# A change to a kernel

A Trainium2 kernel in raw Bass. Each change is traced through the code before it is run; then its result is given, and at the end why.

## The inputs

From the reference program:

~~~python
D_MODEL = 2048
BATCH = 1
SEQ = 256
DEPTH = 2
DEC_BATCH = 8
DEC_SEQ = 8
PAST_LEN = 2048
PAGE_SIZE = 128
N_MIXERS = 2
N_POOL_LAYERS = (DEPTH + 1) // 2
N_MLSTM_LAYERS = DEPTH // 2
POOL_WINDOWS = (2, 4, 8, 16)
N_POOL_GROUPS = len(POOL_WINDOWS)
POOL_GROUP_DIM = D_MODEL // N_POOL_GROUPS
POOL_BUF = max(POOL_WINDOWS) - 1
MLSTM_HEADS = 4
QK_DIM = D_MODEL // 2
V_DIM = D_MODEL
QK_HEAD_DIM = QK_DIM // MLSTM_HEADS
V_HEAD_DIM = V_DIM // MLSTM_HEADS
MLSTM_IN_DIM = 2 * QK_DIM + 2 * V_DIM + 2 * MLSTM_HEADS
CHUNK = 64
GATE_CAP = 15.0
D_FF = 4 * D_MODEL
EPS = 1e-6
kernel_name = "hybrid_pool_mlstm_decoder_step"
_drawn_inputs = setup_inputs
def setup_inputs(seed: int = 0) -> dict:
    key = jax.random.key(seed)
    ks = jax.random.split(key, 20)
    nrm = jax.random.normal
    f32 = jnp.float32
    b_i = 0.1 * nrm(ks[10], (N_MLSTM_LAYERS, MLSTM_HEADS), f32)
    b_f = jnp.linspace(3.0, 6.0, MLSTM_HEADS, dtype=f32)[None, :] + 0.1 * nrm(ks[11], (N_MLSTM_LAYERS, MLSTM_HEADS), f32)
    return {
        "x_prompt": nrm(ks[0], (BATCH, SEQ, D_MODEL), f32),
        "x_sample": nrm(ks[1], (DEC_BATCH, DEC_SEQ, D_MODEL), f32),
        "state_pool": nrm(ks[2], (N_POOL_LAYERS, DEC_BATCH, POOL_BUF, D_MODEL), f32),
        "state_mlstm_C": 0.05 * nrm(ks[3], (N_MLSTM_LAYERS, DEC_BATCH, MLSTM_HEADS, QK_HEAD_DIM, V_HEAD_DIM), f32),
        "state_mlstm_n": 0.1 * nrm(ks[4], (N_MLSTM_LAYERS, DEC_BATCH, MLSTM_HEADS, QK_HEAD_DIM), f32),
        "state_mlstm_m": nrm(ks[5], (N_MLSTM_LAYERS, DEC_BATCH, MLSTM_HEADS), f32),
        "norm_mix": 1.0 + 0.02 * nrm(ks[6], (DEPTH, D_MODEL), f32),
        "norm_ffn": 1.0 + 0.02 * nrm(ks[7], (DEPTH, D_MODEL), f32),
        "norm_final": 1.0 + 0.02 * nrm(ks[8], (D_MODEL,), f32),
        "pool_w": nrm(ks[9], (N_POOL_LAYERS, N_POOL_GROUPS, POOL_GROUP_DIM, POOL_GROUP_DIM), f32) * POOL_GROUP_DIM ** -0.5,
        "pool_scale": 1.0 + 0.02 * nrm(ks[12], (N_POOL_LAYERS, D_MODEL), f32),
        "mlstm_w_in": nrm(ks[13], (N_MLSTM_LAYERS, D_MODEL, MLSTM_IN_DIM), f32) * D_MODEL ** -0.5,
        "mlstm_b_gate": jnp.concatenate([b_i, b_f], axis=-1),
        "mlstm_head_norm": 1.0 + 0.02 * nrm(ks[14], (N_MLSTM_LAYERS, V_DIM), f32),
        "mlstm_w_out": nrm(ks[15], (N_MLSTM_LAYERS, V_DIM, D_MODEL), f32) * V_DIM ** -0.5,
        "ffn_w_up": nrm(ks[16], (DEPTH, D_MODEL, D_FF), f32) * D_MODEL ** -0.5,
        "ffn_w_down": nrm(ks[17], (DEPTH, D_FF, D_MODEL), f32) * D_FF ** -0.5,
    }
def setup_inputs(seed=0):
    import zlib
    import numpy as np
    out = dict(_drawn_inputs(seed))
    spreads = {}
    factors = {}
    for name, (base, spread) in spreads.items():
        noise = np.random.default_rng([zlib.crc32(name.encode()), seed]).standard_normal(out[name].shape)
        drawn = base * np.exp(spread * noise) if base else spread * noise
        out[name] = __import__('jax').numpy.asarray(drawn.astype(out[name].dtype))
    for name, factor in factors.items():
        out[name] = (out[name] * factor).astype(out[name].dtype)
    return out
~~~

## The kernel

This version passes the check below. Parts that the changes do not touch are left out, as marked.

~~~python
from contextlib import ExitStack
import numpy as np
import concourse.bass as bass
from concourse import mybir
F32 = mybir.dt.float32
F32R = mybir.dt.float32r
ACT = mybir.ActivationFunctionType
ALU = mybir.AluOpType
P = 128
D = 2048
KT = D // P
TP, NSEQ, TS = 256, 8, 8
NS = NSEQ * TS
T = TP + NS
TT = 3
ROWS = (P, P, NS)
EPS = 1e-6
RING = 4
CK = 2
NC = 512
MT = NC // P
CH = KT // CK
LEAD = 3
GROUPS = 4
PAD = 15
B0, B1, BS, BP = 0, P + 16, 2 * P + 16, 2 * P + 16 + NS
B_ALL = BP + NS
# ... lines 28 to 32 left out
D_FF = 4 * D
SLICES = D_FF // D
# ... lines 35 to 38 left out
def chunk_no(s, c):
    return s * CH + (2 * GROUPS + c)
def used(s, c):
    return s * (CH + MT - 1) + (5 * GROUPS + (c + 1 if c < CH - 1 else CH + MT - 1))
def tile_done(s, m):
    return s * (CH + MT - 1) + (5 * GROUPS + CH + m)
# ... lines 45 to 54 left out
def tiles_out(s, m):
    return s * MT + (MT * GROUPS + m + 1)
def fill_list():
    prep = lambda h: [("turn", h, t) for t in range(TT)] + [("rows", h, 0), ("score", h, 0)]
# ... lines 59 to 80 left out
def bc(ap, shape):
    return ap.unsqueeze(1).broadcast_to(shape)
def build(nc, A, O):
    with ExitStack() as ctx:
# ... lines 85 to 89 left out
        def sem(name):
            return ctx.enter_context(nc.semaphore(name))
        hT = sb("hT", [P, KT, T])
        w_raw = sb("w_raw", [P, RING, CK, NC])
        w_hi = sb("w_hi", [P, RING, CK, NC], F32R)
        w_lo = sb("w_lo", [P, RING, CK, NC], F32R)
        ident = sb("ident", [P, P])
# ... lines 97 to 99 left out
        seqmask = sb("seqmask", [P, TT, 1 + NSEQ])
# ... lines 101 to 107 left out
        xcol = sb("xcol", [P, 4])
        rcol = sb("rcol", [P, 4])
# ... lines 110 to 112 left out
        with ExitStack() as r:
            xrow = sb("xrow", [P, TT, D], F32, r)
            gain = sb("gain", [P, D], F32, r)
# ... lines 116 to 123 left out
        with ExitStack() as r:
            band = sb("band", [P, GROUPS, B_ALL], F32, r)
            srow = sb("srow", [P, D], F32, r)
            junk = sb("junk", [P, D], F32, r)
            u = sb("u", [P, TT, D], F32, r)
        with ExitStack() as r:
# ... lines 130 to 133 left out
            with ExitStack() as r2:
                scan_p = [head_rows(f"scan_p{i}", [P + TP], r2) for i in range(2)]
                scan_s = [head_rows(f"scan_s{i}", [NSEQ, 4 + TS], r2) for i in range(2)]
# ... lines 137 to 144 left out
            yrow = sb("yrow", [P, TT, D], F32, r)
        with ExitStack() as r:
# ... lines 147 to 158 left out
            qwm = sb("qwm", [P, 2, NSEQ * (NS + TS)], F32, r)
# ... lines 160 to 162 left out
            nrow = gates_n[0:1 + NSEQ, 0:HEADS * DK]
            gates = gates_n[GP:GP + HEADS, :]
            cols = sb("cols", [P, 6, HEADS], F32, r)
            dect = sb("dect", [1 + NSEQ, HEADS], F32, r)
        rden, r2b, hss = (rv, rden_odd), sqt, acc
# ... lines 168 to 175 stand in the diff
        c_in = [sem(f"c_in{i}") for i in range(3)]
        c_out = [sem(f"c_out{i}") for i in range(3)]
        pool_out = sem("pool_out")
        outs = sem("outs")
        y_out = sem("y_out")
        consts = sem("consts")
        w_hi_ok = sem("w_hi_ok")
        w_lo_ok = sem("w_lo_ok")
        gemm = sem("gemm")
        evicted = sem("evicted")
# ... lines 186 to 192 stand in the diff
        dve = sem("dve_chain")
        pool_c = sem("pool_chain")
        act_c = sem("act_chain")
        vec_turned = sem("vec_turned")
# ... lines 197 to 248 left out
        w_up = [A["ffn_w_up"][i].rearrange("(c t p) n -> c p t n", t=CK, p=P) for i in range(2)]
        w_down = [A["ffn_w_down"][i].rearrange("(s c t p) n -> s c p t n", c=CH, t=CK, p=P) for i in range(2)]
        w_qkvo = A["mlstm_w_in"][0].rearrange("(c t p) n -> c p t n", t=CK, p=P)
        w_out = A["mlstm_w_out"][0].rearrange("(c t p) n -> c p t n", t=CK, p=P)
        w_pool = A["pool_w"][0].rearrange("g (c t p) n -> g c p t n", t=CK, p=P)
        w_gate = A["mlstm_w_in"][0].rearrange("(k p) n -> p k n", p=P)[:, :, 2 * HEADS * DK + 2 * D:]
        c_dram = A["state_mlstm_C"][0].rearrange("b h (t p) n -> b h p t n", p=P)
# ... lines 256 to 259 left out
        def tok(t):
            return slice(t * P, t * P + ROWS[t])
# ... lines 262 to 269 left out
        def seqs(row, a=0):
            return row[:, a + TP:a + T].rearrange("h (b t) -> h b t", t=TS)
        def scan(eng, link, op):
            for n in range(8):
                w, a, b = 1 << n, scan_p[n % 2], scan_p[1 - n % 2]
                link(eng.tensor_tensor(b[:, P:], a[:, P:], a[:, P - w:P + TP - w], op))
            for n in range(3):
                w, a, b = 1 << n, scan_s[n % 2], scan_s[1 - n % 2]
                link(eng.tensor_tensor(b[:, :, 4:], a[:, :, 4:], a[:, :, 4 - w:4 + TS - w], op))
# ... lines 279 to 289 stand in the diff
                src = src.rearrange("(k p) -> k p", p=P) if len(src.shape) == 1 else src.rearrange("l (k p) -> (l k) p", p=P)
                sp.dma_start(vrow[at:at + src.shape[0], :], src).then_inc(vecs_in, 16)
            def load(s, c, src):
                sp.wait_ge(w_lo_ok, chunk_no(s, c) - RING + 1)
                sp.dma_start(w_raw[:, c % RING], src).then_inc(w_in[c % RING], 16)
            def state_load(h, b):
                if b > 1:
                    sp.wait_ge(c_out[c_slot(b)], 16 * (c_stores(h, b) - 1))
                elif h:
                    sp.wait_ge(c_out[c_slot(b)], 16 * c_stores(h - 1, b + 6))
                sp.dma_start(cst[:, c_slot(b)], c_dram[b, h]).then_inc(c_in[c_slot(b)], 16)
            def state_store(h, b):
                if b == "prompt":
                    sp.wait_ge(drained, FILL["updp", h, 0])
                    sp.wait_ge(drained_a, ACT_FILL["updp", h, 0])
                    sp.dma_start(c_new_p[h], cst[:, 0]).then_inc(c_out[0], 16)
                else:
                    sp.wait_ge(drained, FILL["upd", h, b])
                    sp.dma_start(c_new[b, h], cst[:, c_slot(b)]).then_inc(c_out[c_slot(b)], 16)
            for g in range(GROUPS):
                for c in range(2):
                    n = 2 * g + c
                    if n >= RING:
                        sp.wait_ge(w_lo_ok, n - RING + 1)
                    sp.dma_start(w_raw[:, n % RING], w_pool[g, c]).then_inc(w_in[n % RING], 16)
                if g == 2:
                    sp.wait_ge(u_ok, TT * GROUPS)
                    sp.dma_start(O["pool_prompt"][0, 0], u[P - PAD:P, 1, :]).then_inc(pool_out, 16)
                    for b in range(NSEQ):
                        sp.dma_start(O["pool_sample"][0, b, PAD - TS:, :], u[b * TS:(b + 1) * TS, 2, :]).then_inc(pool_out, 16)
                    sp.dma_start(O["pool_sample"][0, :, 0:PAD - TS, :], A["state_pool"][0, :, TS:PAD, :]).then_inc(pool_out, 16)
            def ffn(layer, s0):
                with sp.Fori(0, SLICES) as sl:
                    with sp.Fori(0, MT) as j:
                        for c in range(CH):
                            load(s0 + sl * 8 + j, c, w_up[layer][c][:, :, bass.ds(sl * D + j * NC, NC)])
                    with sp.Fori(0, MT) as j:
                        for c in range(CH):
                            load(s0 + 4 + sl * 8 + j, c, w_down[layer][sl, c][:, :, bass.ds(j * NC, NC)])
            ffn(0, S_FFN0)
            with sp.Fori(0, 8) as j:
                for c in range(CH):
                    load(S_QKV + j, c, w_qkvo[c][:, :, bass.ds(j * NC, NC)])
            sp.wait_ge(op_lo_ok, 2 * KT)
            sp.wait_ge(a_lo_ok, SLICES * KT)
            for b in range(2):
                state_load(0, b)
            for q in range(HEADS + 1):
                for c in range(CH):
                    if q < HEADS:
                        load(S_O + q, c, w_qkvo[c][:, :, (8 + q) * NC:(9 + q) * NC])
                    else:
                        load(S_OUT, c, w_out[c][:, :, 0:NC])
# ... lines 343 to 352 left out
            with sp.Fori(1, MT) as j:
                for c in range(CH):
                    load(S_OUT + j, c, w_out[c][:, :, bass.ds(j * NC, NC)])
            ffn(1, S_FFN1)
            for n, halves in enumerate(zip(ACT_HALVES, DVE_HALVES)):
                for done, (t, half) in zip((y_done_a, y_done_d), halves):
                    sp.wait_ge(done, n + 1)
                    y = O["y_prompt"][0, t * P:(t + 1) * P, :] if t < 2 else O["y_sample"].rearrange("b t d -> (b t) d")
                    cut = slice(half * D // 2, (half + 1) * D // 2)
                    sp.dma_start(y[:, cut], yrow[0:ROWS[t], t, cut]).then_inc(y_out, 16)
            for i in range(3):
                sp.wait_ge(c_out[i], 16 * 3 * HEADS)
            sp.wait_ge(pool_out, 16 * (2 + NSEQ))
            sp.wait_ge(outs, 16 * 4)
            sp.wait_ge(y_out, 16 * 2 * TT)
        @block.gpsimd
        def _(pool):
            n_chain = [0]
            def link(ins):
                n_chain[0] += 1
                ins.then_inc(pool_c, 1)
                pool.wait_ge(pool_c, n_chain[0])
# ... lines 375 to 406 stand in the diff
            link(pool.memset(causal_s[:, :], 0.0))
            select(causal_s[:, :], [[1, NS]], -1, fill=NEG)
            select(causal_s[:, :].rearrange("p (b t) -> p b t", t=TS), [[-TS, NSEQ], [0, TS]], 1, fill=NEG)
            link(pool.memset(seqmask[:, :, :], 0.0))
            link(pool.memset(seqmask[:, 0:2, 0:1], 1.0))
            link(pool.memset(seqmask[:, 2, 1:], 1.0))
            for at in (0, NS):
                select(seqmask[at:at + NS, 2, 1:], [[-TS, NSEQ]], 1)
                select(seqmask[at:at + NS, 2, 1:], [[TS, NSEQ]], -1, base=TS - 1)
            link(pool.memset(sel[:, :, :], 0.0))
            select(sel[:, :, :], [[-1, HEADS], [0, P]], 1, op=ALU.not_equal, fill=1.0)
            with nc.allow_non_contiguous_dma("a few values"):
                pool.dma_start(bgate[:, :], A["mlstm_b_gate"][0].rearrange("(g h) -> h g", h=HEADS)).then_inc(small_in, 16)
                pool.dma_start(m0[:, :], A["state_mlstm_m"][0].rearrange("b h -> h b")).then_inc(small_in, 16)
            def squares(j, base, tiles=KT):
                if j:
                    pool.wait_ge(r_inv, 2 * j)
                link(pool.memset(acc[:, :], 0.0))
                for k in range(tiles):
                    pool.wait_ge(evicted, base + k + 1)
                    pool.tensor_tensor(sqt[:, :], hT[:, k, :], hT[:, k, :], ALU.mult).then_inc(sq_ok, 1)
                    pool.wait_ge(sq_ok, KT * j + k + 1)
                    pool.tensor_tensor(acc[:, :], acc[:, :], sqt[:, :], ALU.add).then_inc(ssq_ok, 1)
# ... lines 430 to 436 left out
            def hidden_tiles(first, s, k0):
                for m in range(MT):
# ... lines 439 to 441 left out
                    pool.tensor_tensor(sq[:, m % 2], relu[:, m], relu[:, m], ALU.mult).then_inc(a_sq_ok, 1)
                    pool.wait_ge(a_sq_ok, first + m + 1)
                    pool.wait_ge(a_hi_ok, first + m + 1)
                    pool.tensor_tensor(lo, sq[:, m % 2:m % 2 + 1], hi.bitcast(F32), ALU.subtract).then_inc(a_lo_ok, 1)
# ... lines 446 to 454 left out
            for n, at in enumerate((GP, 64)):
                pool.tensor_tensor(gw_lo[:, :, at:at + HEADS], gw_raw[:, :, n * HEADS:(n + 1) * HEADS],
                                   gw_hi[:, :, at:at + HEADS].bitcast(F32), ALU.subtract).then_inc(gw_lo_ok, 1)
            squares(1, MT * GROUPS + MT * (S_QKV - MT))
# ... lines 459 to 462 left out
            pool.dma_start(nrow[1:, :], A["state_mlstm_n"][0].rearrange("b h d -> b (h d)")).then_inc(small_in, 16)
            pool.wait_ge(tanh_ok, 4)
            scan(pool, link, ALU.add)
            link(pool.tensor_copy(nbrow[:, 0:TP], scan_p[0][:, P:]))
            link(pool.tensor_copy(seqs(nbrow), scan_s[1][:, :, 4:]))
            link(pool.tensor_scalar(grow[:, :], grow[:, :], CAP, None, ALU.mult))
            link(pool.tensor_tensor(grow[:, :], grow[:, :], nbrow[:, :], ALU.add))
# ... lines 470 to 475 left out
            m0b = m0[:, :].unsqueeze(2).broadcast_to([HEADS, NSEQ, TS])
            last_s = seqs(mrow)[:, :, TS - 1]
            last_p = mrow[:, TP - 1:TP]
            link(pool.memset(gates[:, R_DEC:R_WK], 0.0))
            link(pool.tensor_scalar(gates[:, R_NEGM:R_E], mrow[:, :], -1.0, None, ALU.mult))
            link(pool.tensor_tensor(gates[:, R_E:R_WI], nbrow[:, :], mrow[:, :], ALU.subtract))
            link(pool.tensor_tensor(gates[:, R_WI:R_DEC].rearrange("h (b t) -> h b t", t=TS), m0b, seqs(mrow), ALU.subtract))
            link(pool.tensor_scalar(gates[:, R_DEC:R_DEC + 1], last_p, -1.0, None, ALU.mult))
            link(pool.tensor_tensor(gates[:, R_DEC + 1:R_DEC + 1 + NSEQ], m0[:, :], last_s, ALU.subtract))
            link(pool.tensor_tensor(gates[:, R_WK:R_WK + TP], grow[:, 0:TP], last_p.broadcast_to([HEADS, TP]), ALU.subtract))
            link(pool.tensor_tensor(seqs(gates, R_WK), seqs(grow),
                                    last_s.unsqueeze(2).broadcast_to([HEADS, NSEQ, TS]), ALU.subtract))
            link(pool.tensor_tensor(mnew[:, 0:1], last_p, nbrow[:, TP - 1:TP], ALU.subtract))
            link(pool.tensor_tensor(mnew[:, 1:], last_s, seqs(nbrow)[:, :, TS - 1], ALU.subtract))
# ... lines 490 to 495 left out
            def weigh_keys(h):
                pool.wait_ge(drained, FILL["turn", h, 2])
                kp, ks = kvp[:, :, DV:], kvs[:, h % 2, DV:]
                pool.tensor_tensor(kp, kp, cols[:, 1:4:2, h].unsqueeze(2).broadcast_to([P, 2, DK]),
                                   ALU.mult).then_inc(kw_ok, 1)
                pool.tensor_scalar(ks, ks, cols[:, 5, h:h + 1], None, ALU.mult).then_inc(kw_ok, 1)
            def head_squares(h):
                pool.wait_ge(att_s, h + 1)
                s4 = qkv[:, sq_block(h):sq_block(h) + 4, :]
                link(pool.tensor_tensor(s4, att(h), att(h), ALU.mult))
                link(pool.tensor_tensor(s4[:, 0:2], s4[:, 0:2], s4[:, 2:4], ALU.add))
                if h:
                    pool.wait_ge(x3_filled, X3_USES[f"ms{h - 1}"])
                pool.tensor_tensor(hss[:, :], s4[:, 0], s4[:, 1], ALU.add).then_inc(hss_ok, 1)
# ... lines 510 to 522 left out
            squares(2, MT * GROUPS + MT * S_OUT)
            ffn(1, S_FFN1)
            squares(3, MT * GROUPS + MT * (S_END - MT), KT - MT)
        @block.scalar
        def _(act):
# ... lines 528 to 536 left out
            def slab(s, after=None, mid=None, last=False):
# ... lines 538 to 541 left out
                    elif not last:
                        split(s + 1, c - CH)
                    if mid and i in mid:
                        mid[i]()
                for m in range(MT):
# ... lines 547 to 553 stand in the diff
                act.wait_ge(consts, 1)
                if t:
                    act.wait_ge(x_sq, t)
                act.activation(junk[0:ROWS[t], :], xrow[0:ROWS[t], t, :], ACT.Square,
# ... lines 558 to 568 stand in the diff
                act.activation(op_hi[:, k, :], hT[:, k, :], ACT.Copy, scale=scale).then_inc(op_hi_ok, 1)
            def d_hi(g):
                for i in range(MT):
                    act.wait_ge(d_ok, MT * g + i + 1)
                    act.activation(a_hi[:, MT * g + i, :], X[i][:, 0:T], ACT.Copy).then_inc(d_hi_ok, 1)
# ... lines 574 to 576 left out
            act.wait_ge(u_ok, TT * GROUPS)
            for g in range(GROUPS):
                for n in (2 * g + LEAD, 2 * g + LEAD + 1):
                    split_pool(n) if n < 8 else split(0, n - 8)
                if g + 2 < GROUPS:
# ... lines 582 to 595 left out
            def ffn(layer, s0, rj):
                f0 = KT * SLICES * layer
                slab(s0, hidden(s0, f0, 0), {6: lambda: root(rj, Rb[:, :], rv[:, :])})
# ... lines 599 to 611 left out
            for j in range(MT):
                s = S_QKV - MT + j
                slab(s, norm_op(s, 1, V_MIX + KT))
                if j == 0:
                    act.wait_ge(small_in, 48)
                    act.wait_ge(gw_lo_ok, 2)
                    for n, at in enumerate((GP, 64)):
                        act.activation(gw_hi[:, :, at:at + HEADS], gw_raw[:, :, n * HEADS:(n + 1) * HEADS],
                                       ACT.Copy).then_inc(gw_hi_ok, 1)
            slab(S_QKV, None, {6: lambda: root(2, Rb[:, :], rv[:, :])})
# ... lines 622 to 628 left out
            act.activation(scan_s[0][:, :, 4:], gz[:, 1, TP:].rearrange("h (b t) -> h b t", t=TS), ACT.Ln,
# ... lines 630 to 634 left out
            def prep(h, i):
                p = h % 2
                if i < TT:
# ... lines 638 to 640 left out
                elif i == TT:
# ... lines 642 to 646 left out
            slab(S_QKV + 7, None, {i + 1: (lambda i=i: prep(0, i)) for i in range(TT + 1)})
            def root2(h):
                act.wait_ge(r2_inv, h + 1)
                act.activation(r2b[:, :], r2b[:, :], ACT.Sqrt).then_inc(r2_ok, 1)
# ... lines 651 to 658 left out
            for h in range(HEADS):
# ... lines 660 to 665 left out
                for c in range(CH):
# ... lines 667 to 675 left out
                    if h + 1 < HEADS and 1 <= c <= TT + 1:
# ... lines 677 to 704 left out
            def keep(j):
                act.wait_ge(y_turned, j + 1)
                act.activation(yrow[:, 0, j * NC:(j + 1) * NC], X[0][:, :], ACT.Copy).then_inc(y_kept_a, 1)
                act.activation(yrow[0:NS, 2, j * NC:(j + 1) * NC], X[2][0:NS, :], ACT.Copy).then_inc(y_kept_a, 1)
            def end_square(m):
                act.wait_ge(evicted, tiles_out(S_END - 1, m))
                act.activation(relu[:, m, :], hT[:, KT - MT + m, :], ACT.Square).then_inc(sq_end, 1)
            act.wait_ge(a_lo_ok, 2 * SLICES * KT)
            for j in range(MT):
                slab(S_END - MT + j, end_square if j == MT - 1 else None, {2: lambda: keep(j - 1)} if j else None,
# ... lines 715 to 721 stand in the diff
                y = yrow[0:ROWS[t], t, half * D // 2:(half + 1) * D // 2]
                act.activation(y, y, ACT.Copy, scale=rcol[0:ROWS[t], t:t + 1]).then_inc(y_done_a, 1)
        @block.vector
        def _(v):
            n_chain = [0]
            def link(ins):
                n_chain[0] += 1
                ins.then_inc(dve, 1)
                v.wait_ge(dve, n_chain[0])
            def lo_of(slot):
                v.tensor_tensor(w_lo[:, slot], w_raw[:, slot], w_hi[:, slot].bitcast(F32), ALU.subtract).then_inc(w_lo_ok, 1)
# ... lines 733 to 738 left out
            def slab(s, evict, mid=None, last=False):
# ... lines 740 to 745 left out
                    if mid and i in mid:
                        mid[i]()
                for m in range(MT):
                    v.wait_ge(gemm, tile_done(s, m))
# ... lines 750 to 763 stand in the diff
                    v.wait_ge(d_hi_ok, k + 1)
                    v.tensor_tensor(a_lo[:, k, :], X[i][:, 0:T], a_hi[:, k, :].bitcast(F32), ALU.subtract).then_inc(d_lo_ok, 1)
            def op_split(j, k, col):
                v.wait_ge(op_hi_ok, KT * j + k + 1)
# ... lines 768 to 777 stand in the diff
            normalised(1)
            split_pool(0)
            d_lo(0)
            normalised(2)
# ... lines 782 to 785 left out
            for g in range(GROUPS):
                for n in (2 * g + LEAD, 2 * g + LEAD + 1):
                    split_pool(n) if n < 8 else split(0, n - 8)
                for m in range(MT):
                    k = MT * g + m
                    v.wait_ge(gemm, pool_tile(g, m))
                    v.scalar_tensor_tensor(out=hT[:, k, :], in0=G[:, m, 0:T], scalar=vec(V_SCALE + k), in1=hT[:, k, :],
                                           op0=ALU.mult, op1=ALU.add).then_inc(evicted, 1)
                if g + 2 < GROUPS:
# ... lines 795 to 798 left out
            def hidden(s, first):
                def evict(m):
# ... lines 801 to 803 left out
                    v.scalar_tensor_tensor(out=relu[:, m], in0=G[:, m, 0:T], scalar=0.0, in1=Rb[:, :], op0=ALU.max,
                                           op1=ALU.mult).then_inc(evicted, 1)
                return evict
            def add(k0):
                def evict(m):
                    h = hT[:, bass.ds(k0 + m, 1), :]
                    v.tensor_tensor(h, G[:, m:m + 1, 0:T], h, ALU.add).then_inc(evicted, 1)
                return evict
            def add_norm(s, j, col):
                k0 = (s % 4) * MT
                def evict(m):
                    h = hT[:, k0 + m, :]
                    v.tensor_tensor(h, G[:, m, 0:T], h, ALU.add).then_inc(evicted, 1)
# ... lines 817 to 820 left out
                return evict
            def ffn(layer, s0, rj):
                f0 = KT * SLICES * layer
                def norm():
# ... lines 825 to 831 stand in the diff
                with v.Fori(0, MT) as j:
                    slab(s0 + 4 + j, add(j * MT))
                with v.Fori(1, SLICES - 1) as sl:
                    with v.Fori(0, MT) as j:
                        slab(s0 + sl * 8 + j, hidden(s0 + sl * 8 + j, f0 + sl * KT + j * MT))
                    with v.Fori(0, MT) as j:
                        slab(s0 + 4 + sl * 8 + j, add(j * MT))
# ... lines 839 to 845 left out
            def proj(pos):
                def evict(m):
                    v.tensor_tensor(qkv[:, bass.ds(pos(m), 1), :], G[:, m:m + 1, 0:T], bc(Rb[:, :], [P, 1, T]),
                                    ALU.mult).then_inc(evicted, 1)
# ... lines 850 to 852 left out
            def norm():
                v.wait_ge(r_sum, 2)
                inverse(2, rv[:, :], X[3][:, 0:T], D)
            def gate_rows():
# ... lines 857 to 863 stand in the diff
            slab(S_QKV + 1, proj(q_pos(1)))
            with v.Fori(0, 2) as j:
                slab(S_QKV + 2 + j, proj(k_pos(j)))
            v.wait_ge(g_ok, 1)
            scan(v, link, ALU.max)
            v.tensor_scalar(mrow[:, 0:TP], scan_p[0][:, P:], 0.0, None, ALU.max).then_inc(m_ok, 1)
            v.tensor_tensor(seqs(mrow), scan_s[1][:, :, 4:], m0[:, :].unsqueeze(2).broadcast_to([HEADS, NSEQ, TS]),
# ... lines 871 to 878 left out
            def prep(h, i):
                p = h % 2
                if i < TT:
# ... lines 882 to 884 left out
                elif i == TT:
# ... lines 886 to 889 left out
                    v.scalar_tensor_tensor(out=eb[:, 0:P], in0=negm[:, 0:P], scalar=cols[:, 0, h:h + 1], in1=causal[:, :],
                                           op0=ALU.add, op1=ALU.add)
                    v.tensor_scalar(eb[:, P:TP], negm[:, P:TP], cols[:, 0, h:h + 1], None, ALU.add)
                    v.scalar_tensor_tensor(out=eb[:, TP:384], in0=negm[:, P:TP], scalar=cols[:, 2, h:h + 1],
                                           in1=causal[:, :], op0=ALU.add, op1=ALU.add)
                    v.scalar_tensor_tensor(out=eb[0:NS, 384:448], in0=negm[0:NS, TP:T], scalar=cols[0:NS, 4, h:h + 1],
                                           in1=causal_s[0:NS, :], op0=ALU.add, op1=ALU.add).then_inc(drained, 1)
                else:
                    v.wait_ge(filled, FILL["score", h, 0])
                    v.wait_ge(eb_exp, 2 * h + 2)
                    v.scalar_tensor_tensor(out=ST[:, 0:384], in0=X[0][:, 0:384], scalar=QSCALE, in1=eb[:, 0:384],
                                           op0=ALU.mult, op1=ALU.mult)
                    v.scalar_tensor_tensor(out=ST[0:NS, 384:448], in0=X[0][0:NS, 384:448], scalar=QSCALE,
                                           in1=eb[0:NS, 384:448], op0=ALU.mult, op1=ALU.mult)
                    v.tensor_copy(nts[:, :], X[1][:, 0:18]).then_inc(drained, 1)
                    v.wait_ge(drained_a, ACT_FILL["rows", h, 0])
                    for t in range(2):
                        ins = v.scalar_tensor_tensor(out=qw[:, t, :], in0=qkv[:, head_block(h) + t, TP:T], scalar=QSCALE,
                                                     in1=EW[:, p, T:T + NS], op0=ALU.mult, op1=ALU.mult)
                    link(ins)
                    v.wait_ge(drained, FILL["score", h, 0])
                    for t in range(2):
                        ins = v.tensor_tensor(qn[:, t, :].rearrange("p (b t) -> p b t", t=TS),
                                              qw[:, t, :].rearrange("p (b t) -> p b t", t=TS),
                                              nts[:, 9 * t + 1:9 * t + 9].unsqueeze(2).broadcast_to([P, NSEQ, TS]), ALU.mult)
                    ins.then_inc(prep_ok, 1)
            slab(S_QKV + 7, proj(lambda m: KT + 12 + m),
                 {0: token_gates, **{i + 1: (lambda i=i: prep(0, i)) for i in range(TT + 2)}})
            def mean_square(h):
                v.wait_ge(x3_filled, X3_USES[f"ms{h}"])
                v.tensor_scalar(r2b[:, :], X[3][:, 0:T], 1.0 / DV, EPS, ALU.mult, ALU.add).then_inc(x3_read, 1)
                v.wait_ge(x3_read, X3_USES[f"ms{h}"])
                v.reciprocal(r2b[:, :], r2b[:, :]).then_inc(r2_inv, 1)
            def gated(h):
# ... lines 924 to 926 left out
                for i in range(4):
                    ins = v.scalar_tensor_tensor(out=att(h)[:, i], in0=att(h)[:, i], scalar=vec(V_HEAD + 4 * h + i),
                                                 in1=r2b[:, :], op0=ALU.mult, op1=ALU.mult)
                link(ins)
                v.tensor_tensor(att(h), att(h), z4, ALU.mult).then_inc(att_ok, 1)
            def a_lo_of(k):
                v.wait_ge(att_hi_ok, k + 1)
                v.tensor_tensor(a_lo[:, k, :], qkv[:, KT + k, :], a_hi[:, k, :].bitcast(F32), ALU.subtract).then_inc(att_lo_ok, 1)
            def samples_out(h):
                v.wait_ge(x2_turned, h + 1)
                v.tensor_tensor(att(h)[:, :, TP:T], X[2][:, 0:4 * NS].rearrange("p (a t) -> p a t", t=NS),
                                bc(rden[h % 2][:, TP:T], [P, 4, NS]), ALU.mult).then_inc(att_s, 1)
            def key_lo(h, b):
                v.wait_ge(kwb_hi_ok, NSEQ * h + b + 1)
                half = slice(NS, 2 * NS)
                v.scalar_tensor_tensor(out=kwb[half, b % 2, :], in0=kvs[half, h % 2, DV:],
                                       scalar=seqmask[half, 2, 1 + b:2 + b], in1=kwb[half, b % 2, :].bitcast(F32),
                                       op0=ALU.mult, op1=ALU.subtract).then_inc(kwb_ok, 1)
            for h in range(HEADS):
# ... lines 946 to 949 left out
                link(v.scalar_tensor_tensor(out=rd[:, :], in0=X[3][:, 0:T], scalar=-1.0, in1=EW[:, p, 0:T],
                                            op0=ALU.mult, op1=ALU.max))
                v.tensor_tensor(rd[:, :], X[3][:, 0:T], rd[:, :], ALU.max).then_inc(x3_read, 1)
                v.wait_ge(x3_read, X3_USES[f"den{h}"])
                link(v.reciprocal(rd[:, :], rd[:, :]))
                v.wait_ge(filled, FILL["num", h, 0])
                for i in range(2):
                    ins = v.tensor_tensor(att(h)[:, 2 * i:2 * i + 2, 0:TP], X[i][:, :].rearrange("p (a t) -> p a t", t=TP),
                                          bc(rd[:, 0:TP], [P, 2, TP]), ALU.mult)
# ... lines 959 to 961 left out
                for t in range(2):
                    ins = v.tensor_copy(qwm[:, t, :].rearrange("p (b r) -> p b r", r=NS + TS)[:, :, 0:TS],
                                        qw[:, t, :].rearrange("p (b t) -> p b t", t=TS))
                ins.then_inc(qwm_ok, 1)
                v.wait_ge(v_hi_ok, h + 1)
                v.tensor_tensor(v_lo[:, :], kvs[:, p, 0:DV], v_hi[:, :].bitcast(F32), ALU.subtract).then_inc(v_lo_ok, 1)
# ... lines 968 to 972 left out
                v.scalar_tensor_tensor(out=nh, in0=nh, scalar=dect[:, h:h + 1], in1=X[3][0:1 + NSEQ, 0:DK],
                                       op0=ALU.mult, op1=ALU.add).then_inc(x3_read, 1)
                for c in range(CH):
# ... lines 976 to 984 left out
                    if h + 1 < HEADS and 1 <= c <= TT + 2:
# ... lines 986 to 993 left out
                    if c == CH - 1:
                        for m in range(MT):
                            v.wait_ge(gemm, tile_done(S_O + h, m))
                            v.tensor_tensor(qkv[:, z_block(h) + m, :], G[:, m, 0:T], Rb[:, :], ALU.mult).then_inc(evicted, 1)
                    v.wait_ge(filled, FILL["upd", h, c])
                    for t in range(2):
                        st = cst[:, c_slot(c), t, :]
                        ins = v.scalar_tensor_tensor(out=st, in0=st, scalar=EW[:, p, T + NS + 1 + c:T + NS + 2 + c],
                                                     in1=X[t][:, :], op0=ALU.mult, op1=ALU.add)
# ... lines 1003 to 1019 left out
            def keep(j):
                v.wait_ge(y_turned, j + 1)
                v.tensor_copy(yrow[:, 1, j * NC:(j + 1) * NC], X[1][:, :]).then_inc(y_kept_d, 1)
            for j in range(MT):
                def evict(m, j=j):
                    k = j * MT + m
                    h = hT[:, k, :]
                    v.tensor_tensor(h, G[:, m, 0:T], h, ALU.add).then_inc(evicted, 1)
                    v.wait_ge(evicted, tiles_out(S_END - MT + j, m))
                    v.tensor_scalar(yT[:, k, :], h, vec(V_FIN + k), None, ALU.mult).then_inc(y_ok, 1)
                slab(S_END - MT + j, evict, {2: lambda: keep(j - 1)} if j else None, last=j == MT - 1)
# ... lines 1031 to 1040 stand in the diff
                y = yrow[0:ROWS[t], t, half * D // 2:(half + 1) * D // 2]
                v.tensor_scalar(y, y, rcol[0:ROWS[t], t:t + 1], None, ALU.mult).then_inc(y_done_d, 1)
        @block.tensor
        def _(pe):
            def turn(out, in_, rows=P):
                if in_.shape[-1] == P:
                    return pe.transpose(out, in_, ident[0:rows, 0:rows])
                return pe.matmul(out, in_, ident[0:rows, 0:rows], start=True, stop=True, skip_group_check=True)
            def chunk(slot, hi, lo, k0, first, last, tile=None, ready=None):
                for m in range(MT):
                    if tile:
                        tile(m)
                    for t in range(CK):
# ... lines 1054 to 1056 left out
                        w = slice(m * P, (m + 1) * P)
# ... lines 1058 to 1065 left out
            def slab(s, hi, lo, ready=None, mid=None):
                for c in range(CH):
                    pe.wait_ge(w_lo_ok, chunk_no(s, c) + 1)
                    free = (lambda m: pe.wait_ge(evicted, s * MT + (MT * (GROUPS - 1) + m + 1))) if c == 0 else None
# ... lines 1070 to 1073 left out
            for t in range(TT):
                pe.wait_ge(x_in[t], 16)
                for q in range(GROUPS):
                    n = GROUPS * t + q
                    if n >= MT:
                        pe.wait_ge(x_kept, n - MT + 1)
                    for i in range(MT):
                        k = MT * q + i
                        ins = pe.transpose(G[:, n % MT, i * ROWS[t]:(i + 1) * ROWS[t]], xrow[0:ROWS[t], t, k * P:(k + 1) * P],
                                           ident[0:ROWS[t], 0:ROWS[t]])
                    ins.then_inc(x_turned, 1)
            pe.wait_ge(vecs_in, 16 * 5)
# ... lines 1086 to 1091 stand in the diff
                        pe.wait_ge(d_lo_ok, MT * (g - 1) + i + 1)
                    pe.matmul(X[i][:, 0:P + 16], u[:, 0, f], band[:, g, B0:B1], start=True, stop=False, skip_group_check=True)
                    pe.matmul(X[i][:, P:TP], u[:, 1, f], band[:, g, B1:BS], start=False, stop=False, skip_group_check=True)
# ... lines 1095 to 1102 stand in the diff
                if g + 1 < GROUPS:
                    differences(g + 1)
                pe.wait_ge(d_lo_ok, MT * (g + 1))
                for c in range(2):
                    n = 2 * g + c
                    pe.wait_ge(w_lo_ok, n + 1)
                    if n == 0:
                        pe.wait_ge(x_kept, TT * GROUPS)
# ... lines 1111 to 1156 left out
            def token_gates():
                pe.wait_ge(gates_exp, 1)
                pe.wait_ge(gz_ok, 3)
                eye = ident[GP:GP + HEADS, GP:GP + HEADS]
                for t in range(TT):
                    for n, row in enumerate((grow[:, tok(t)], gates[:, R_WK + t * P:R_WK + t * P + ROWS[t]])):
                        at = 4 * (2 * t + n)
                        for r in range(0, P, ROWS[t]):
                            pe.matmul(X[0][r:r + ROWS[t], at:at + HEADS], row, eye, start=at == 0, stop=True,
# ... lines 1166 to 1168 left out
            def prep(h, i):
                q = head_block(h)
                if i < TT:
                    bank_free(("turn", h, i))
                    pe.wait_ge(evicted, tiles_out(S_QKV + (7 if h else 4), MT - 1))
                    for r in range(0, P, ROWS[i]):
                        for n in range(4):
                            turn(X[0][r:r + ROWS[i], n * P:(n + 1) * P], qkv[:, KT + 4 * h + n, tok(i)])
                        for n in range(2):
                            ins = turn(X[1][r:r + ROWS[i], n * P:(n + 1) * P], qkv[:, q + 2 + n, tok(i)])
                elif i == TT:
# ... lines 1180 to 1182 left out
                else:
                    bank_free(("score", h, 0))
                    first = True
                    for rows, a, b, at in ((P, 0, TP, 0), (P, P, TP, TP), (NS, TP, T, 384)):
                        for t in range(2):
                            pe.matmul(X[0][0:rows, at:at + b - a], qkv[:, q + 2 + t, a:a + rows], qkv[:, q + t, a:b],
# ... lines 1189 to 1191 left out
                    for t in range(2):
                        ins = pe.matmul(X[1][:, 9 * t:9 * t + 9], nrow[:, h * DK + t * P:h * DK + (t + 1) * P],
                                        ident[0:9, 0:9], start=t == 0, stop=True, skip_group_check=True)
                ins.then_inc(filled, 1)
            slab(S_QKV + 7, op_hi, op_lo, None, lambda c: token_gates() if c == 0 else prep(0, c - 1) if c <= TT + 2 else None)
# ... lines 1197 to 1206 left out
            for h in range(HEADS):
# ... lines 1208 to 1218 left out
                for n in range(4):
                    w = slice(n * P, (n + 1) * P)
                    at = (n % 2) * TP
                    pe.matmul(X[n // 2][:, at:at + TP], kvp[:, 0, w], ST[:, 0:TP], start=n % 2 == 0, stop=False,
                              skip_group_check=True)
                    ins = pe.matmul(X[n // 2][:, at + P:at + TP], kvp[:, 1, w], ST[:, TP:384], start=False, stop=True,
# ... lines 1225 to 1230 left out
                for t in range(TT):
                    ins = pe.matmul(X[3][0:1 + NSEQ, 0:DK], seqmask[0:ROWS[t], t, :],
                                    kvp[:, t, DV:] if t < 2 else kvs[0:NS, p, DV:], start=t == 0, stop=t == TT - 1)
                ins.then_inc(x3_filled, 1)
                for c in range(CH):
# ... lines 1236 to 1252 left out
                    if h + 1 < HEADS and 1 <= c <= TT + 2:
# ... lines 1254 to 1273 left out
            def y_back(j):
# ... lines 1275 to 1278 left out
                for t in range(TT):
                    for m in range(MT):
                        ins = turn(X[t][0:ROWS[t], m * P:(m + 1) * P], yT[:, j * MT + m, tok(t)])
                ins.then_inc(y_turned, 1)
            def token_sums(x, first, last):
                for t in range(TT):
                    ins = pe.matmul(X[3][0:ROWS[t], t:t + 1], x[:, tok(t)], ones[:, 0:1], start=first and t == 0, stop=last,
# ... lines 1286 to 1297 left out
_INS = ["x_prompt", "x_sample", "state_pool", "state_mlstm_C", "state_mlstm_n", "state_mlstm_m", "norm_mix",
        "norm_ffn", "norm_final", "pool_w", "pool_scale", "mlstm_w_in", "mlstm_b_gate", "mlstm_head_norm",
        "mlstm_w_out", "ffn_w_up", "ffn_w_down"]
_OUTS = [("y_prompt", (1, TP, D)), ("y_sample", (NSEQ, TS, D)), ("pool_prompt", (1, 1, PAD, D)),
# ... lines 1302 to 1308 left out
    arrays, ins, outs = {}, {}, {}
# ... lines 1310 to 1312 left out
        ins[name] = nc.dram_tensor(f"in_{name}", a.shape, F32, kind="ExternalInput").ap()
# ... lines 1314 to 1318 left out
~~~

## The check

Each version is built for the chip and then run in the instruction-level simulator with its race detector on. The run must end, and the outputs must be finite and agree with the reference within bounds. A version can fail by a data race, a semaphore race, a deadlock, NaN or inf, wrong values, a read of memory that it has not written, or a refusal by the build. The simulator fills memory that was never written with NaN and refuses most reads of bytes that still belong to an earlier tile. The race detector takes semaphore waits and drains, with what follows from them, as order. Queue order serves between TensorE's matmuls and transposes, except in the row-tile case below; on another engine it does not order a compute instruction's write after an earlier compute instruction's read, whatever the distance. It also counts as data races, when nothing orders them, two engines on one PSUM bank and 32-partition quadrant, reads included; two matmuls from different row tiles of one tiling mode into one bank and quadrant; and two Pool instructions in which different Q7 cores both read or both write the same 16 partitions, the cores being counted from each operand's start partition. A wait on an engine's compute instruction covers its earlier compute instructions. Most reads of SBUF or PSUM bytes last written under another tensor's name are refused, padding included.

## Change 1, to the kernel above

~~~diff
--- before.py
+++ after.py
@@ -168,8 +168,8 @@
         G = ctx.enter_context(nc.psum_tensor("G", [P, MT, 512], F32))
         X = [ctx.enter_context(nc.psum_tensor(f"X{i}", [P, 512], F32)) for i in range(4)]
         x_in = [sem(f"x_in{t}") for t in range(TT)]
-        state_in = sem("state_in")
-        gain_in = sem("gain_in")
+        state_in = [sem(f"state_in{i}") for i in range(2)]
+        gain_in = [sem(f"gain_in{i}") for i in range(2)]
         vecs_in = sem("vecs_in")
         small_in = sem("small_in")
         w_in = [sem(f"w_in{i}") for i in range(RING)]
@@ -186,7 +186,10 @@
         x_sq = sem("x_sq")
         x_turned = sem("x_turned")
         x_kept = sem("x_kept")
-        bands_ok = sem("bands_ok")
+        band_drawn = sem("band_drawn")
+        band_ok = sem("band_ok")
+        r0_inv = sem("r0_inv")
+        r0_ok = sem("r0_ok")
         r_sum = sem("r_sum")
         r_inv = sem("r_inv")
         r_ok = sem("r_ok")
@@ -279,11 +282,16 @@
         block = ctx.enter_context(nc.Block())
         @block.sync
         def _(sp):
+            state = A["state_pool"][0].rearrange("b r d -> (b r) d")
+            parts = (slice(0, NC), slice(NC, D))
             for t in range(TT):
                 src = A["x_prompt"][0, t * P:(t + 1) * P, :] if t < 2 else A["x_sample"].rearrange("b t d -> (b t) d")
+                if t == 2:
+                    sp.dma_start(gain[:, parts[0]], A["norm_mix"][0:1, parts[0]].broadcast_to([P, NC])).then_inc(gain_in[0], 16)
                 sp.dma_start(xrow[0:ROWS[t], t, :], src).then_inc(x_in[t], 16)
-            sp.dma_start(gain[:, :], A["norm_mix"][0:1, :].broadcast_to([P, D])).then_inc(gain_in, 16)
-            sp.dma_start(srow[0:NSEQ * PAD, :], A["state_pool"][0].rearrange("b r d -> (b r) d")).then_inc(state_in, 16)
+            sp.dma_start(srow[0:NSEQ * PAD, parts[0]], state[:, parts[0]]).then_inc(state_in[0], 16)
+            sp.dma_start(gain[:, parts[1]], A["norm_mix"][0:1, parts[1]].broadcast_to([P, D - NC])).then_inc(gain_in[1], 16)
+            sp.dma_start(srow[0:NSEQ * PAD, parts[1]], state[:, parts[1]]).then_inc(state_in[1], 16)
             for name, at in (("norm_mix", V_MIX), ("norm_ffn", V_FFN), ("norm_final", V_FIN),
                              ("pool_scale", V_SCALE), ("mlstm_head_norm", V_HEAD)):
                 src = A[name]
@@ -375,32 +383,26 @@
             def select(ap, pattern, cm, base=0, op=ALU.is_ge, fill=0.0):
                 link(pool.affine_select(out=ap, in_=ap, compare_op=op, fill=fill, base=base, pattern=pattern,
                                         channel_multiplier=cm))
-            link(pool.memset(xcol[:, :], 1.0))
+            link(pool.memset(rcol[:, :], 1.0))
             link(pool.memset(ident[:, :], 0.0))
             pool.affine_select(out=ident[:, :], in_=ident[:, :], compare_op=ALU.not_equal, fill=1.0, base=0,
                                pattern=[[-1, P]], channel_multiplier=1).then_inc(consts, 1)
             pool.wait_ge(consts, 1)
             for g in range(GROUPS):
-                link(pool.memset(band[:, g, :], 1.0 / (2 << g)))
-            for n in range(PAD):
-                link(pool.memset(band[:, GROUPS - 1, n:n + 1], 1.0 / (n + 1)))
-            for g in range(GROUPS - 1):
                 w = 2 << g
-                link(pool.tensor_copy(band[:, g, 0:w - 1], band[:, GROUPS - 1, 0:w - 1]))
-            for at, n in ((B0, P + 16), (B1, P), (BS, NS)):
-                select(band[:, :, at:at + n], [[0, GROUPS], [1, n]], -1)
-                for g in range(GROUPS if n > NS else 2):
-                    select(band[:, g, at:at + n], [[-1, n]], 1, base=(2 << g) - 1)
-            same = band[:, :, BS:BS + NS].rearrange("p g (b t) -> p g b t", t=TS)
-            for g in range(GROUPS):
-                select(same[:, g], [[-TS, NSEQ], [0, TS]], 1)
+                link(pool.memset(band[:, g, :], 1.0 / w))
+                for n in range(w - 1):
+                    link(pool.memset(band[:, g, n:n + 1], 1.0 / (n + 1)))
+                for at, n in ((B0, P + 16), (B1, P), (BS, NS)):
+                    select(band[:, g, at:at + n], [[1, n]], -1)
+                    if w < TS or n > NS:
+                        select(band[:, g, at:at + n], [[-1, n]], 1, base=w - 1)
+                same = band[:, g, BS:BS + NS].rearrange("p (b t) -> p b t", t=TS)
+                select(same, [[-TS, NSEQ], [0, TS]], 1)
                 past = band[:, g, BP:BP + NS].rearrange("p (b t) -> p b t", t=TS)
-                select(past, [[-PAD, NSEQ], [-1, TS]], 1, base=(2 << g) - 16)
-                select(past, [[PAD, NSEQ], [0, TS]], -1, base=PAD - 1)
-            for at, n in ((B0, P), (B1, P), (BS, NS)):
-                ins = pool.tensor_tensor(band[:, :, at:at + n], band[:, :, at:at + n], bc(ident[:, 0:n], [P, GROUPS, n]),
-                                         ALU.subtract)
-            ins.then_inc(bands_ok, 1)
+                select(past, [[-PAD, NSEQ], [-1, TS]], 1, base=w - 16)
+                pool.affine_select(out=past, in_=past, compare_op=ALU.is_ge, fill=0.0, base=PAD - 1,
+                                   pattern=[[PAD, NSEQ], [0, TS]], channel_multiplier=-1).then_inc(band_drawn, 1)
             link(pool.memset(ones[:, :], 1.0))
             link(pool.memset(causal[:, :], 0.0))
             select(causal[:, :], [[1, P]], -1, fill=NEG)
@@ -547,7 +549,7 @@
                     if after:
                         after(m)
             def root(j, dst, src):
-                act.wait_ge(r_inv, 2 * j + 2)
+                act.wait_ge(r_inv, 2 * j)
                 act.activation(dst, src, ACT.Sqrt).then_inc(r_ok, 1)
             for t in range(TT):
                 act.wait_ge(x_in[t], 16)
@@ -558,11 +560,14 @@
                                accum_out=xcol[0:ROWS[t], t:t + 1]).then_inc(x_sq, 1)
                 for q in range(GROUPS):
                     n = GROUPS * t + q
+                    if q == 1:
+                        act.wait_ge(r0_inv, 2 * t + 2)
+                        r = rcol[0:ROWS[t], t:t + 1]
+                        act.activation(r, r, ACT.Sqrt).then_inc(r0_ok, 1)
                     act.wait_ge(x_turned, n + 1)
                     act.activation(hT[:, MT * q:MT * q + MT, tok(t)],
                                    G[:, n % MT, 0:MT * ROWS[t]].rearrange("p (a r) -> p a r", r=ROWS[t]),
                                    ACT.Copy).then_inc(x_kept, 1)
-            root(0, rcol[:, 0:TT], rcol[:, 0:TT])
             split_pool(0)
             split_pool(1)
             def op_split(j, k, scale):
@@ -715,7 +720,7 @@
                      last=j == MT - 1)
             keep(MT - 1)
             root(4, rcol[:, 0:TT], rcol[:, 0:TT])
-            act.wait_ge(r_ok, 5)
+            act.wait_ge(r_ok, 4)
             act.wait_ge(y_kept_a, 2 * MT)
             act.wait_ge(y_kept_d, MT)
             for t, half in ACT_HALVES:
@@ -750,14 +755,31 @@
                     evict(m)
             def inverse(j, dst, src, n):
                 v.tensor_scalar(dst, src, 1.0 / n, EPS, ALU.mult, ALU.add).then_inc(r_inv, 1)
-                v.wait_ge(r_inv, 2 * j + 1)
+                v.wait_ge(r_inv, 2 * j - 1)
                 v.reciprocal(dst, dst).then_inc(r_inv, 1)
+            def tile_inverse(t):
+                v.wait_ge(x_sq, t + 1)
+                r = rcol[0:ROWS[t], t:t + 1]
+                v.tensor_scalar(r, xcol[0:ROWS[t], t:t + 1], 1.0 / D, EPS, ALU.mult, ALU.add).then_inc(r0_inv, 1)
+                v.wait_ge(r0_inv, 2 * t + 1)
+                v.reciprocal(r, r).then_inc(r0_inv, 1)
+            def less_token(g):
+                v.wait_ge(band_drawn, g + 1)
+                for at, n in ((B0, P), (B1, P), (BS, NS)):
+                    ins = v.tensor_tensor(band[:, g, at:at + n], band[:, g, at:at + n], ident[:, 0:n], ALU.subtract)
+                ins.then_inc(band_ok, 1)
             def normalised(g):
                 cols_g = slice(g * NC, (g + 1) * NC)
+                v.wait_ge(gain_in[1 if g else 0], 16)
                 for t in range(TT):
                     rows = slice(0, ROWS[t])
+                    if g == 0:
+                        tile_inverse(t)
+                        v.wait_ge(r0_ok, t + 1)
                     v.scalar_tensor_tensor(out=u[rows, t, cols_g], in0=xrow[rows, t, cols_g], scalar=rcol[rows, t:t + 1],
                                            in1=gain[rows, cols_g], op0=ALU.mult, op1=ALU.mult).then_inc(u_ok, 1)
+                if g:
+                    less_token(g)
             def d_lo(g):
                 for i in range(MT):
                     k = MT * g + i
@@ -768,10 +790,7 @@
                 v.scalar_tensor_tensor(out=op_lo[:, k, :], in0=hT[:, k, :], scalar=vec(col + k),
                                        in1=op_hi[:, k, :].bitcast(F32), op0=ALU.mult, op1=ALU.subtract).then_inc(op_lo_ok, 1)
             v.wait_ge(consts, 1)
-            v.wait_ge(x_sq, TT)
-            inverse(0, rcol[:, 0:TT], xcol[:, 0:TT], D)
-            v.wait_ge(gain_in, 16)
-            v.wait_ge(r_ok, 1)
+            less_token(0)
             normalised(0)
             v.wait_ge(vec_turned, 1)
             v.tensor_copy(vecs[:, :], X[3][:, T:T + V_ALL]).then_inc(vecs_ok, 1)
@@ -825,7 +844,7 @@
                     v.wait_ge(r_sum, rj)
                     inverse(rj, rv[:, :], X[3][:, 0:T], D)
                 def ready():
-                    v.wait_ge(r_ok, rj + 1)
+                    v.wait_ge(r_ok, rj)
                 slab(s0, hidden(s0, f0), {5: norm, 7: ready})
                 with v.Fori(1, MT) as j:
                     slab(s0 + j, hidden(s0 + j, f0 + j * MT))
@@ -857,7 +876,7 @@
                 v.wait_ge(small_in, 32)
                 v.tensor_scalar(bgate[:, :], bgate[:, :], 1.0 / CAP, None, ALU.mult).then_inc(gz_ok, 1)
                 v.wait_ge(gates_sum, 1)
-                v.wait_ge(r_ok, 3)
+                v.wait_ge(r_ok, 2)
                 v.tensor_tensor(gz[:, 0, :], X[0][GP:GP + HEADS, 0:T], Rb[GP:GP + HEADS, :], ALU.mult).then_inc(gz_ok, 1)
                 v.tensor_tensor(gz[:, 1, :], X[0][64:64 + HEADS, 0:T], Rb[64:64 + HEADS, :], ALU.mult).then_inc(gz_ok, 1)
             slab(S_QKV, proj(q_pos(0)), {5: norm, 7: gate_rows})
@@ -1031,10 +1050,10 @@
             v.wait_ge(r_sum, 4)
             v.tensor_scalar(rcol[:, 0:2], X[3][:, 0:2], 1.0 / D, EPS, ALU.mult, ALU.add)
             v.tensor_scalar(rcol[0:NS, 2:3], X[3][0:NS, 2:3], 1.0 / D, EPS, ALU.mult, ALU.add).then_inc(r_inv, 1)
-            v.wait_ge(r_inv, 9)
+            v.wait_ge(r_inv, 7)
             v.reciprocal(rcol[:, 0:TT], rcol[:, 0:TT]).then_inc(r_inv, 1)
             keep(MT - 1)
-            v.wait_ge(r_ok, 5)
+            v.wait_ge(r_ok, 4)
             v.wait_ge(y_kept_a, 2 * MT)
             v.wait_ge(y_kept_d, MT)
             for t, half in DVE_HALVES:
@@ -1086,6 +1105,8 @@
             pe.transpose(X[3][:, T:T + V_ALL], vrow[0:V_ALL, :], ident[0:V_ALL, 0:V_ALL]).then_inc(vec_turned, 1)
             def differences(g):
                 pe.wait_ge(u_ok, TT * (g + 1))
+                pe.wait_ge(band_ok, g + 1)
+                pe.wait_ge(state_in[1 if g else 0], 16)
                 for i in range(MT):
                     f = slice((MT * g + i) * P, (MT * g + i + 1) * P)
                     if g:
@@ -1095,8 +1116,6 @@
                     pe.matmul(X[i][:, TP:T], u[0:NS, 2, f], band[0:NS, g, BS:BP], start=False, stop=False, skip_group_check=True)
                     pe.matmul(X[i][:, TP:T], srow[0:NSEQ * PAD, f], band[0:NSEQ * PAD, g, BP:B_ALL], start=False, stop=True,
                               skip_group_check=True).then_inc(d_ok, 1)
-            pe.wait_ge(bands_ok, 1)
-            pe.wait_ge(state_in, 16)
             pe.wait_ge(vecs_ok, 1)
             differences(0)
             for g in range(GROUPS):
~~~

### Trace

**Step 1. Hunks in order.**
- Semaphores: `state_in` and `gain_in` become lists of two. `bands_ok` goes; `band_drawn`, `band_ok`, `r0_inv`, `r0_ok` arrive.
- SP: `gain` and `srow` each load in two column parts, 0:512 and 512:2048; the first `gain` part goes before `x_in[2]`.
- Pool: the 1.0 memset moves from `xcol` to `rcol`; `band` is drawn group by group, and the identity subtraction leaves Pool.
- ACT: `root` waits for `2 * j`; a per-tile Sqrt on `rcol` sits at `q == 1`; `root(0, ...)` goes; the last `r_ok` wait becomes 4.
- Vector: `inverse` waits for `2 * j - 1`; `tile_inverse` and `less_token` are new; `normalised` calls them; `r_ok` and `r_inv` constants drop.
- PE: `differences` waits on `band_ok` and `state_in[...]`; the two early waits go.

**Step 2. Renumbered `r_inv` and `r_ok`.** With inverse 0 off this semaphore, inverses 1, 2 and 3 bring `r_inv` to 2, 4 and 6. The end adds 7 (the tensor_scalar on `rcol[0:NS, 2:3]`) and 8 (the reciprocal).
- `v.wait_ge(r_inv, 2 * j - 1)` gives 1, 3, 5, and the end waits for 7, each the increment just issued.
- `root(2)` waits for 4 and `root(4)` for 8. `r_ok` reaches 1, 2, 3, 4, against `ready` at `rj`, `gate_rows` at 2 and the end at 4.

The counts agree.

**Step 3. Does Pool's unedited `pool.wait_ge(r_inv, 2 * j)` in `squares` now hang?** `squares(1)` needs 2, which inverse 1 supplies in the first FFN's first slab (`{5: norm, ...}`). Pool reaches `squares(1)` after its work on that FFN's hidden tiles. `squares(2)` needs 4, from inverse 2 in `slab(S_QKV, ...)`; `squares(3)` needs 6, from inverse 3 at the start of `ffn(1, S_FFN1)`. Each inverse feeds on the preceding `squares` call, never on the one that waits. The wait is stricter than before but has no cycle. Whether left-out lines wait on `r_inv` cannot be seen.

**Step 4. The per-tile root, run by hand.** Vector passes `consts`, then `less_token(0)` waits for `band_drawn` 1, for which Pool waits only on itself.
- t=0: ACT's Square raises `x_sq` to 1. Vector writes `rcol[0:128, 0]` (`r0_inv` 1), waits for 1, takes the reciprocal (2). ACT at n=1 waits for 2, does Sqrt, and raises `r0_ok` to 1; Vector waits for that and writes `u`.
- t=1: the values are 3, 4 and `r0_ok` 2.
- t=2: rows 0:64, values 5, 6 and `r0_ok` 3.

Could ACT and Vector block each other? ACT's Square for t+1 needs the remaining `x_turned` of tile t, which PE gives from `x_in[t]` and `x_kept`; the `x_kept` counts that PE waits for there are copies of earlier tiles, which ACT has already passed. With q=0 ACT has already raised `x_kept`. Vector's `gain_in[0]` comes from an SP DMA with no wait before it. There is no cycle, and each of the new semaphores has one incrementing engine.

**Step 5. `rcol` and `xcol` bytes.** Is unwritten memory read now that `xcol` has no memset? `tile_inverse` reads `xcol[0:ROWS[t], t:t + 1]`, exactly the range ACT's `accum_out` wrote before `x_sq` t+1. At the end `v.reciprocal(rcol[:, 0:TT], ...)` and `root(4, rcol[:, 0:TT], ...)` cover `rcol[64:128, 2]`, which `link(pool.memset(rcol[:, :], 1.0))` filled with 1.0. That memset finishes before `consts`, on which ACT and Vector wait. Columns of different tiles are different bytes. The end's overwrite of `rcol` comes after Vector's early scalar reads: those raise `u_ok`, PE waits on it in `differences`, and its `gemm` results come back to Vector.

**Step 6. Early `u_ok`.** Formerly `normalised` waited for `r_ok` 1, issued after all twelve `x_kept`. Now `u_ok` can reach 12 while PE still transposes `xrow` tile 2, quarters 2 and 3. Does anyone reuse `xrow` on the strength of `u_ok` alone? ACT itself passes all `x_kept` waits on `x_turned` 12 before `split_pool(0)`. Vector's `d_lo` waits on `d_hi_ok`, hence on ACT. SP uses `u_ok` only to store `u`. `vecs` waits on `vec_turned`, a PE instruction after the transposes. The region layout is partly left out, but each printed consumer closes behind ACT or PE.

**Step 7. Band contents.** Columns: B0=0, B1=144, BS=272, BP=336, B_ALL=400.
- Group 0, w=2: fill 1/2, column 0 is 1.0. Group 3, w=16: columns 0 to 14 are 1/(n+1). The old copy of `0:w-1` gave the same.
- The lower select keeps col − p ≥ 0 in each of three ranges, as the old four-group pattern did.
- The window select used `range(GROUPS if n > NS else 2)`; `w < TS or n > NS` with TS=8 picks w=2 and 4 for BS, the same groups.
- `same` and `past` have the same patterns; base `w - 16` equals `(2 << g) - 16`.

Every step but the last per group is linked. The last carries `band_drawn`, and the next Pool write is to another group's columns, or after group 3 to `ones`, with the same start partition and so the same core split.

**Step 8. `less_token`.** Vector waits for `band_drawn` g+1, then subtracts `ident[:, 0:n]` over disjoint ranges of 128, 128 and 64 columns, all operands starting at partition 0. The Trainium skill's VectorE page describes a hang for two SBUF inputs in different quadrants, which these are not. `band_ok` on the third instruction covers the earlier two. PE waits `band_ok` g+1 before reading group g. `ident` was finished before `consts`.

**Step 9. Split loads.** Group 0 uses columns 0:512: `gain_in[0]` and `state_in[0]`. Groups 1 to 3 use 512 upward: index 1 of each. For group 1, i=0, f starts at 512. The `srow` reads stop at row 120, which both parts load. Each semaphore gets one DMA and is awaited at 16, the full count the Trainium skill's DMA page requires. The `gain` source repeats a row, which a source may do.

**Step 10. Order of PE and Vector around `differences`.** `differences(0)` needs `u_ok` 3, `band_ok` 1 and `vecs_ok` 1, all before Vector's `d_lo(0)`. `differences(1)` needs `normalised(1)`, which stands before `d_lo(0)`, and its `less_token(1)` needs only Pool. `normalised(2)` follows `d_lo(0)`, whose inputs come from `differences(0)`. The place of `normalised(3)` is left out. No cycle appears.

**Step 11. Weighing.** No fault was found. The riskiest new access is Vector reading `rcol` per tile while ACT still works on the others, closed by `v.wait_ge(r0_ok, t + 1)`. Next is the weaker `u_ok`, closed by ACT's own `x_turned` waits. What remains is the chance of a left-out wait on renumbered semaphores. The forecast is a pass.

Verdict before the run: it passes the check (chance of passing: 88 in 100).

### Result

The version passed the check.

## Why change 1 passed

A near version read memory that it had not written, or went out of bounds:

~~~text
RuntimeError: Attempt to read data for sbuf tensor rcol (id: 23) accessed memory that's partially uninitialized
~~~

From that version to this one:

~~~diff
--- before.py
+++ after.py
@@ -384,5 +384,5 @@
                 link(pool.affine_select(out=ap, in_=ap, compare_op=op, fill=fill, base=base, pattern=pattern,
                                         channel_multiplier=cm))
-            link(pool.memset(xcol[:, :], 1.0))
+            link(pool.memset(rcol[:, :], 1.0))
             link(pool.memset(ident[:, :], 0.0))
             pool.affine_select(out=ident[:, :], in_=ident[:, :], compare_op=ALU.not_equal, fill=1.0, base=0,
~~~

The rule: a VectorE instruction's read may not touch bytes nothing has written. The check states it, and the near run's message enforces it. The tightest place is `rcol[64:128, 2]`. Tile 2 has `ROWS` of 64, so `tile_inverse` and the new Sqrt write only rows 0:64 of column 2. At the end `v.tensor_scalar(rcol[0:NS, 2:3], ...)` again writes 64 rows, and then `v.reciprocal(rcol[:, 0:TT], rcol[:, 0:TT])` reads all 128.

In the passing kernel `inverse(0, rcol[:, 0:TT], xcol[:, 0:TT], D)` wrote every row of those columns, with `xcol` filled by `link(pool.memset(xcol[:, :], 1.0))`. The change drops that whole-column write. `link(pool.memset(rcol[:, :], 1.0))`, finished before `consts`, now supplies the missing 64 rows.

The near version differs only in that memset's target, still `xcol`. Its message names `rcol` as partially uninitialized. The instruction is not named; of the printed reads, the final reciprocal is the likely one, since it comes before `root(4, rcol[:, 0:TT], rcol[:, 0:TT])` and the earlier reads stay within `ROWS[t]`. The reverse risk is absent: `xcol` is read only where `accum_out` wrote it.

On a chip. No chip run of this version is shown, and a pass in the simulator leaves that open.

The trace in hindsight. The forecast was right. Step 5 decided it: it named `rcol[64:128, 2]`, the wide reciprocal and the memset.

Step 6 is false in "`u_ok` can reach 12 while PE still transposes". After `normalised(0)` Vector executes `v.wait_ge(vec_turned, 1)`, and PE issues that transpose after its whole loop, so `u_ok` is at most 3 until then. The step's conclusion that no printed consumer frees `xrow` too early stands.

Steps 3, 6 and 10 left unseen waits, the region layout and the place of `normalised(3)` open; the pass settles these for the simulator only.

To carry over. When a whole-column computation is replaced by per-tile ones, check whether a later full-height read still covers rows that the short last tile never writes, and which initialisation now fills them.
